# A change to a kernel

A Trainium2 kernel in raw Bass. Each change is traced through the code before it is run; then its result is given, and at the end why.

## The inputs

From the reference program:

~~~python
D_MODEL = 1024
BATCH = 1
SEQ = 1024
DEPTH = 1
DEC_BATCH = 1
DEC_SEQ = 64
PAST_LEN = 512
CHUNK = 64
Q_BLOCK = 128
N_MEM = 256
EPS = 1e-6
BRANCH_W = D_MODEL // 2
N_BRANCH = 3
SB_HEADS = 8
SB_DIM = BRANCH_W // SB_HEADS
SB_W = SB_HEADS * SB_DIM
GLA_HEADS = 4
GLA_DK = 64
GLA_DV = BRANCH_W // GLA_HEADS
GLA_K = GLA_HEADS * GLA_DK
GLA_V = GLA_HEADS * GLA_DV
GLA_RANK = 16
GLA_TAU = 16.0
MEM_HEADS = 4
MEM_DIM = BRANCH_W // MEM_HEADS
MEM_W = MEM_HEADS * MEM_DIM
SPLITS = (SB_W, SB_W, SB_W, GLA_K, GLA_K, GLA_V, GLA_RANK, GLA_V, MEM_W, N_BRANCH * D_MODEL)
IN_W = SB_W * 3 + GLA_K * 2 + GLA_V * 2 + GLA_RANK + MEM_W + N_BRANCH * D_MODEL
N_GROUPS = 4
EXPERTS_PER_GROUP = 8
N_EXPERTS = N_GROUPS * EXPERTS_PER_GROUP
TOP_K = 2
D_EXPERT = D_MODEL // 2
MOE_BLOCK = 128
kernel_name = 'hybrid_stream_sb_gla_hmoe_step'
~~~

The reference program's inputs, by name, type and shape:

~~~text
x_prompt: float32 [1, 1024, 1024]
x_sample: float32 [1, 64, 1024]
mem_prompt: float32 [1, 256, 1024]
cache_sb_k: float32 [1, 1, 512, 8, 64]
cache_sb_v: float32 [1, 1, 512, 8, 64]
state_gla: float32 [1, 1, 4, 64, 128]
cache_mem_k: float32 [1, 1, 256, 4, 128]
cache_mem_v: float32 [1, 1, 256, 4, 128]
norm_mix: float32 [1, 1024]
w_in: float32 [1, 1024, 6672]
w_gla_a2: float32 [1, 16, 256]
b_gla_a: float32 [1, 256]
gla_norm: float32 [1, 512]
norm_mem: float32 [1, 1024]
w_mem_kv: float32 [1, 1024, 1024]
w_branch: float32 [1, 3, 512, 1024]
w_out: float32 [1, 1024, 1024]
norm_ffn: float32 [1, 1024]
w_coarse: float32 [1, 1024, 4]
b_coarse: float32 [1, 4]
w_fine: float32 [1, 4, 1024, 8]
b_fine: float32 [1, 4, 8]
w_e_gate: float32 [1, 32, 1024, 512]
w_e_up: float32 [1, 32, 1024, 512]
w_e_down: float32 [1, 32, 512, 1024]
norm_final: float32 [1024]
~~~

## The kernel

This version passes the check below. Parts that the changes do not touch are left out, as marked.

~~~python
from contextlib import ExitStack
import concourse.bass as bass
from concourse import mybir
F32 = mybir.dt.float32
F32R = mybir.dt.float32r
BF16 = mybir.dt.bfloat16
I32 = mybir.dt.int32
U32 = mybir.dt.uint32
ACT = mybir.ActivationFunctionType
ALU = mybir.AluOpType
AX = mybir.AxisListType
P = 128
D = 1024
KC = D // P
SEQ, DEC = 1024, 64
T = SEQ + DEC
NT = 9
FULL = SEQ // P
# ... lines 19 to 22 left out
SBH, SBD = 8, 64
BW = 512
C_SQ, C_SK, C_SV = 0, 512, 1024
C_GQ, C_GK, C_GV = 1536, 1792, 2048
C_LR, C_GR, C_MQ, C_GT = 2560, 2576, 3088, 3600
RANK, TAU = 16, 16.0
# ... lines 29 to 33 left out
def rows_of(t):
    return P if t < FULL else DEC
class Stage(ExitStack):
# ... lines 37 to 40 left out
    def semaphore(self, name):
# ... lines 42 to 46 left out
def three_pass(nc, out, parts, opens=True, closes=True):
    for i, (wh, wl, xh, xl) in enumerate(parts):
        nc.tensor.matmul(out, wl, xh, start=(opens and i == 0), stop=False)
        nc.tensor.matmul(out, wh, xl, start=False, stop=False)
        last = nc.tensor.matmul(out, wh, xh, start=False, stop=(closes and i == len(parts) - 1))
    return last
def build(nc, io, stop_after=99):
# ... lines 54 to 57 left out
    w_in_k = w_in.rearrange("(k p) n -> p k n", p=P)
# ... lines 59 to 62 left out
    def at(name, shape, dt, off):
        uid[0] += 1
        return nc.alloc_sbuf_tensor_at(f"{name}_{uid[0]}", shape, dt, offset=BASE + off)
    BASE = 16512
    TW = T * 4
    XH, XL = 0, KC * TW
    OS = 2 * KC * TW
    OG, OM = OS + 4 * TW, OS + 8 * TW
    RING = OS + 12 * TW
    CON = RING + 9 * 4096
    R2 = CON + 4096
    END = 212800
    xhi = at("xhi", [P, KC, T], F32R, XH)
    xlo = at("xlo", [P, KC, T], F32R, XL)
# ... lines 77 to 85 left out
    glrT = at("glrT", [P, T], F32, R2)
    R3 = R2 + TW
    def sems(ctx, prefix, names):
        return [ctx.semaphore(f"{prefix}_{n}") for n in names.split()]
    HW = SBH // 2
    kTh = at("kTh", [P, HW, T], F32R, OG)
    kTl = at("kTl", [P, HW, T], F32R, OG + 4 * TW)
    vn = at("vn", [P, NT, BW], F32, OG + 8 * TW)
    Q0 = OG + 8 * TW + 18432
    qh = [at("qh", [P, T], F32R, Q0 + 2 * TW * i) for i in range(2)]
    ql = [at("ql", [P, T], F32R, Q0 + TW + 2 * TW * i) for i in range(2)]
    qbh = at("qbh", [P, P], F32R, R2 + 49152)
    qbl = at("qbl", [P, P], F32R, CON + 3360)
    assert Q0 + 4 * TW + 1024 <= CON
    whk = at("whk", [P, KC, BW], F32R, Q0)
    kn = at("kn", [P, BW], F32, Q0 + 16384)
    wrk = at("wrk", [P, KC, BW], F32, OS)
    wlk = at("wlk", [P, KC, BW], F32R, OS)
# ... lines 104 to 115 stand in the diff
    wlv = at("wlv", [P, KC, BW], F32R, R2 + 32768)
    ATT0, SUF0 = R2 + 16384, R2 + 32768
    attT = [at("attT", [P, 512], F32, SUF0 + off) for off in (4096, 10240, 12288, 14336)]
    over = at("over", [P, T - DEC], BF16, SUF0 + 8192)
    assert SUF0 + 16384 <= R2 + 49152
    vsh = [at("vsh", [P, 3, BW], F32, Q0 + 2 * TW), at("vsh", [P, 6, BW], F32, OS + TW)]
    cvsh = at("cvsh", [P, 4, P], F32, SUF0 + 6144)
    vcol = at("vcol", [P, HW, NT], F32, CON + 3200)
# ... lines 124 to 130 stand in the diff
    STEPS = [(7,), (6, 0), (3, "d"), (5, 1), (4, 2)]
    NS = len(STEPS)
    DSTEP = STEPS.index((3, "d"))
    steps = [(hp, xs) for hp in range(HW) for xs in STEPS]
    NR = len(steps)
# ... lines 136 to 145 left out
    blocks = [[(x, j) for x in xs for j in (range(nblk(x)) if x != "d" else ["cache", "own"])] for _, xs in steps]
    fills = [[b[0:2], b[2:4], b[4:5], b[5:6]] if has_d(t) else [b[i:i + 2] for i in range(0, 8, 2)] for t, b in enumerate(blocks)]
# ... lines 148 to 163 stand in the diff
        tb = own.enter_context(nc.psum_tensor("turned", [P, 1024], F32))
        mix = own.enter_context(nc.psum_tensor("mixed", [P, 1024], F32))
        half = lambda t, i: t[:, 512 * i:512 * i + 512]
        def extent(t, i):
            return (DEC, P) if has_d(t) and i == 3 else (P, 512)
        OBK, PQ = half(mix, 0), half(mix, 1)
# ... lines 170 to 178 stand in the diff
            ctx, "q", "wq_in ck_in cv_in qwh qwl qprod ckturned pahigh palow glrd qbuilt")
        scored, sdone, scanned, tfilled, tcopied, used, ocopied, overlaid = sems(
            ctx, "sb", "scored sdone scanned tfilled tcopied used ocopied overlaid")
        early_in, late_in, last_in, vcol_in, vdiffed, lastdiffed, cvdiffed, vlast, vzeroed = sems(
            ctx, "vd", "early_in late_in last_in vcol_in vdiffed lastdiffed cvdiffed vlast vzeroed")
        block = ctx.enter_context(nc.Block())
# ... lines 185 to 191 left out
        bycol = lambda ap: ap.rearrange("p (k t) -> p k t", k=4)
        @block.sync
        def _(sp):
# ... lines 195 to 198 left out
            def weights(dst, c0, sem):
                for c in range(4):
                    sp.dma_start(dst[:, 2 * c:2 * c + 2, :], w_in_k[:, 2 * c:2 * c + 2, c0:c0 + BW]).then_inc(sem[c], 16)
            def column(x):
                row = vout[x * P + P - 1:x * P + P, :] if x < FULL else vouts[DEC - 1:DEC, :]
                sp.wait_ge(vstored, 16 * x + 16) if x < FULL else sp.wait_ge(vlast, 16)
                with nc.allow_non_contiguous_dma(reason="one value row as a column"):
                    sp.dma_start(vcol[:, :, x], row.rearrange("o (h p) -> p (o h)", p=P)).then_inc(vcol_in, 16)
            def cache_load(hp):
                C = slice(hp * P, (hp + 1) * P)
                sp.dma_start(cvsh[:, 1:4, :], cvf[P - 1:4 * P - 1, C].rearrange("(b p) c -> p b c", p=P)).then_inc(cv_in, 16)
                sp.dma_start(cvsh[1:113, 0, :], cvf[0:112, C]).then_inc(cv_in, 16)
                sp.dma_start(cvsh[113:P, 0, :], cvf[112:P - 1, C]).then_inc(cv_in, 16)
            def shift(dst, j0, j1, sem):
                sp.dma_start(dst[1:113, :, :], vn[0:112, j0:j1, :]).then_inc(sem, 16)
                sp.dma_start(dst[113:P, :, :], vn[112:P - 1, j0:j1, :]).then_inc(sem, 16)
                i0 = max(j0, 1)
                sp.dma_start(dst[0:1, i0 - j0:, :], vn[P - 1:P, i0 - 1:j1 - 1, :]).then_inc(sem, 16)
# ... lines 217 to 221 left out
            for t in range(NT):
# ... lines 223 to 225 left out
                if t + 2 == NT:
                    sp.wait_ge(normed, NT)
                    sp.dma_start(wrq[0][:, :, :], w_in_k[:, :, C_SQ:C_SQ + P]).then_inc(wq_in, 16)
                    sp.dma_start(cks[:, :, :], ckd[:, :, 0:P]).then_inc(ck_in, 16)
                    sp.dma_start(cvs[:, :, :], cvd[:, :, 0:P]).then_inc(cv_in, 16)
                if t:
                    column(t - 1)
                sp.wait_ge(kcopied, t + 1)
                sp.dma_start(kout[t * P:t * P + P, :] if t < FULL else kouts[:, :], kn[0:r, :]).then_inc(kstored, 16)
# ... lines 235 to 237 left out
                sp.wait_ge(vcopied, t + 1)
                sp.dma_start(vout[t * P:t * P + P, :] if t < FULL else vouts[:, :],
                             vn[0:r, t, :]).then_inc(vstored if t < FULL else vlast, 16)
            last = vsh[1][:, 5, :]
            sp.dma_start(last[1:49, :], vn[0:48, FULL, :]).then_inc(last_in, 16)
            sp.dma_start(last[49:DEC, :], vn[48:DEC - 1, FULL, :]).then_inc(last_in, 16)
# ... lines 244 to 252 stand in the diff
            for hp in range(HW - 1):
                sp.wait_ge(used, NF * (NS * hp + DSTEP + 1))
                sp.dma_start(cks[:, :, :], ckd[:, :, (hp + 1) * P:(hp + 2) * P]).then_inc(ck_in, 16)
                sp.dma_start(cvs[:, :, :], cvd[:, :, (hp + 1) * P:(hp + 2) * P]).then_inc(cv_in, 16)
                cache_load(hp + 1)
                q_load(hp + 2)
            sp.wait_ge(kstored, 16 * NT)
# ... lines 260 to 266 stand in the diff
            q_load(HW + 1)
        @block.gpsimd
        def _(pool):
# ... lines 270 to 280 left out
            def cache_differ(hp):
                pool.wait_ge(cv_in, 64 * hp + 64)
                nc.gpsimd.tensor_tensor(cvs[:, :, :], cvsh[:, :, :], cvs[:, :, :], ALU.subtract).then_inc(cvdiffed, 1)
            pool.wait_ge(masks, 1)
# ... lines 285 to 289 left out
            last.then_inc(qbuilt, 1)
            pool.wait_ge(kcopied, NT)
            pool.drain()
            nc.gpsimd.memset(vsh[0][0:1, 0, :], 0.0).then_inc(vzeroed, 1)
            pool.wait_ge(vprod, NT)
# ... lines 295 to 303 left out
            nc.gpsimd.tensor_tensor(vn[0:DEC, FULL, :], shifted(FULL)[0:DEC, :], vn[0:DEC, FULL, :],
                                    ALU.subtract).then_inc(lastdiffed, 1)
# ... lines 306 to 308 left out
        def _(pe):
            def turn_x(t):
                r = rows_of(t)
                pe.wait_ge(normed, t + 1)
                for q in range(2):
                    if t:
                        pe.wait_ge(xlow, 2 * t - 1 + q)
                    for k in range(4):
                        kk = 4 * q + k
                        last = nc.tensor.transpose(half(zz[0], q)[:, k * P:k * P + r],
                                                   xn[0:r, kk * P:(kk + 1) * P], ident[0:r, 0:r])
                    last.then_inc(xturned, 1)
            def keep(count):
# ... lines 322 to 334 stand in the diff
                last.then_inc(prod, 1)
            def turn_k(t):
                r = rows_of(t)
                pe.wait_ge(kcopied, t + 1)
                if t:
                    pe.wait_ge(klow, t)
                for hp in range(HW):
                    last = nc.tensor.transpose(OBK[:, hp * P:hp * P + r], kn[0:r, hp * P:(hp + 1) * P], ident[0:r, 0:r])
                last.then_inc(kturned, 1)
            def free_pq(e):
                i = events.index(e)
                if i and events[i - 1] in nth:
                    pe.wait_ge(palow, nth[events[i - 1]] + 1)
                elif i:
                    pe.wait_ge(glrd, events[i - 1][2] + 1)
            def query(b, g, q):
                c0, n = GROUPS[g]
# ... lines 352 to 359 stand in the diff
                pe.wait_ge(ck_in, 16 * hp + 16)
                if hp:
                    free_pq(("c", hp, 0))
                else:
                    pe.wait_ge(vcopied, FULL)
                for b in range(4):
                    last = nc.tensor.transpose(ckbank(hp)[:, b * P:(b + 1) * P], cks[:, b, :], ident[:, :])
                last.then_inc(ckturned, 1)
            def score(t):
# ... lines 369 to 391 left out
                if has_d(t):
                    pe.wait_ge(qbuilt, 1)
                    pe.wait_ge(palow, max(nth["c", hp, 0], nth["q", hp, 2]) + 1)
                    for c in range(2):
                        out = zz[0][:, 512:1024] if c == 0 else zz[1][:, 448:512]
                        for i in range(3):
                            q = (qbl, qbh, qbh)[i][:, :]
                            k = (ckTh, ckTl, ckTh)[i][:, :] if c == 0 else (kTh, kTl, kTh)[i][:, hp, SEQ:T]
# ... lines 400 to 404 left out
            def turn(t, i):
                hp, xs = steps[t]
                f = NF * t + i
                bank = half(tb, i % 2)
# ... lines 409 to 414 stand in the diff
                        for b in range(4):
                            a = key0(t, "d", 0) + b * P
                            last = nc.tensor.transpose(bank[:, b * P:(b + 1) * P], src[:, a:a + P], ident[:, :])
                    elif j == "own":
                        a = key0(t, "d", 0) + PAST
                        last = nc.tensor.transpose(bank[0:DEC, 0:P], src[:, a:a + DEC], ident[:, :])
                    else:
                        for u in range(2):
                            a = key0(t, x, u) + j * P
                            o = m * 256 + u * P
                            last = nc.tensor.transpose(bank[:, o:o + P], src[:, a:a + P], ident[:, :])
                last.then_inc(tfilled, 1)
            def average(t, i):
                hp, xs = steps[t]
                src = attT[i]
# ... lines 430 to 469 left out
            K = lambda t: natural(t, whk, wlk, kwl, half(zz[1], t % 2), kcopied, kprod)
            V = lambda t: natural(t, whv, wlv, vwl, half(tb, t % 2), vcopied, vprod)
            for t in range(NT):
                K(t)
                if t + 1 < NT:
                    turn_x(t + 1)
# ... lines 476 to 482 stand in the diff
                query(0, 0, q)
            pe.wait_ge(masks, 1)
            pe.wait_ge(klow, NT)
            pe.wait_ge(vcopied, NT)
            for t in range(NR + 1):
                hp, i = t // NS, t % NS
                if t < NR:
                    if i < 3:
                        pe.wait_ge(palow, nth["q", hp, (2, 0, 1)[i]] + 1)
# ... lines 492 to 504 left out
        def _(act):
# ... lines 506 to 514 left out
                act.wait_ge(inverted, t + 1)
                nc.scalar.activation(stat[0:r, 2:3], stat[0:r, 1:2], ACT.Sqrt).then_inc(rooted, 1)
            def x_high(t):
# ... lines 518 to 523 stand in the diff
                act.wait_ge(sem[c], 16)
                nc.scalar.activation(dst[:, 2 * c:2 * c + 2, :], src[:, 2 * c:2 * c + 2, :], ACT.Copy).then_inc(done, 1)
            def k_copy(t):
                act.wait_ge(kprod, t + 1)
                if t:
# ... lines 529 to 544 stand in the diff
                if b < HW:
                    if b == 1:
                        act.wait_ge(vdiffed, FULL)
                    last = nc.scalar.activation(qh[b % 2][:, c0:c0 + n], PQ[:, 0:n], ACT.Copy, scale=SBD ** -0.5)
                    if g == 2:
                        if b:
                            act.wait_ge(scored, 2 * (NS * (b - 1) + DSTEP) + 2)
                        for u in range(2):
                            R = slice(64 * u, 64 * u + 64)
# ... lines 554 to 560 stand in the diff
            def rest(t):
                for u in range(2):
                    act.wait_ge(scored, 2 * t + u + 1)
# ... lines 564 to 566 left out
                    nc.scalar.activation(sfx[t % 2][:, o:o + w], zz[u][:, z0:z0 + w], ACT.Sigmoid, scale=-1.0).then_inc(sdone, 1)
            def evacuate(t, i):
# ... lines 569 to 573 left out
                nc.scalar.activation(attT[i][0:r, 0:w], half(tb, i % 2)[0:r, 0:w], ACT.Copy).then_inc(tcopied, 1)
# ... lines 575 to 592 left out
            for t in range(NT):
                k_copy(t)
                if t + 1 < NT:
                    x_high(t + 1)
                if t + 2 < NT:
                    square(t + 2)
# ... lines 599 to 605 stand in the diff
                    q_split(0)
            q_high(0, 0)
            for t in range(NR + 1):
                hp, i = t // NS, t % NS
                before, amid = slots[t]
# ... lines 611 to 613 left out
                else:
                    if t < NR:
# ... lines 616 to 620 left out
                high(amid)
                if t == 0:
                    q_split(1)
# ... lines 624 to 631 stand in the diff
                r = rows_of(t)
                ve.wait_ge(squared, t + 1)
                nc.vector.tensor_scalar(stat[0:r, 1:2], stat[0:r, 0:1], EPS, None, ALU.add)
# ... lines 635 to 639 left out
                nc.vector.scalar_tensor_tensor(out=xn[0:r, :], in0=xt[0:r, :], scalar=stat[0:r, 2:3], in1=gmix[0:r, :],
                                               op0=ALU.mult, op1=ALU.mult).then_inc(normed, 1)
            def x_low(t):
# ... lines 643 to 648 stand in the diff
            def w_low(dst, src, hi, c, high, done):
                ve.wait_ge(high, c + 1)
                nc.vector.tensor_tensor(dst[:, 2 * c:2 * c + 2, :], src[:, 2 * c:2 * c + 2, :],
                                        hi[:, 2 * c:2 * c + 2, :].bitcast(F32), ALU.subtract).then_inc(done, 1)
# ... lines 653 to 659 stand in the diff
                    ve.wait_ge(vstored, 16 * FULL)
                    ve.wait_ge(early_in, 48)
                elif j == 2:
                    ve.wait_ge(late_in, 48)
                nc.vector.tensor_tensor(vn[:, j, :], shifted(j), vn[:, j, :], ALU.subtract).then_inc(vdiffed, 1)
            def k_low(t):
                r = rows_of(t)
                ve.wait_ge(khigh, t + 1)
                nc.vector.tensor_tensor(kTl[:, :, t * P:t * P + r], bycol(OBK)[:, :, 0:r],
# ... lines 669 to 675 stand in the diff
                    ve.wait_ge(pahigh, nth["q", b, g] + 1)
                    last = nc.vector.scalar_tensor_tensor(out=ql[b % 2][:, c0:c0 + n], in0=PQ[:, 0:n], scalar=SBD ** -0.5,
                                                          in1=qh[b % 2][:, c0:c0 + n].bitcast(F32), op0=ALU.mult,
                                                          op1=ALU.subtract)
                    if g == 2:
                        for u in range(2):
                            R = slice(64 * u, 64 * u + 64)
                            last = nc.vector.scalar_tensor_tensor(out=qbl[R, R], in0=PQ[R, SEQ - c0:n], scalar=SBD ** -0.5,
                                                                  in1=qbh[R, R].bitcast(F32), op0=ALU.mult,
                                                                  op1=ALU.subtract)
                    last.then_inc(palow, 1)
            def c_low(hp):
                ve.wait_ge(pahigh, nth["c", hp, 0] + 1)
                nc.vector.tensor_tensor(ckTl[:, :], ckbank(hp), ckTh[:, :].bitcast(F32), ALU.subtract).then_inc(palow, 1)
# ... lines 690 to 721 left out
            nc.vector.tensor_copy(identb[:, :], ident[:, :]).then_inc(masks, 1)
# ... lines 723 to 734 left out
            for t in range(NT):
                if t + 1 < NT:
                    x_low(t + 1)
                if t + 2 < NT:
# ... lines 739 to 746 stand in the diff
                    q_split(0)
            for j in range(4):
# ... lines 749 to 751 left out
            for t in range(NR + 2):
                hp, i = t // NS, t % NS
                if t >= 2:
                    collect(t - 2)
                before, amid = slots[t] if t <= NR else ([], [])
# ... lines 757 to 759 left out
                else:
                    if t < NR:
                        scan(t, 0)
                    low(before)
                if t < NR:
                    scan(t, 1)
                low(amid)
                if t == 0:
# ... lines 768 to 775 stand in the diff
    units = [(b, g) for b, (kind, i) in enumerate(BLOCKS[:-1]) for g in range(1 if kind in ("mk", "mv") else 3)]
    first = {kind: units.index((b, 0)) for b, kind in enumerate(BLOCKS[:-1])}
# ... lines 778 to 784 left out
    assert f + 13824 <= CON
# ... lines 786 to 823 left out
    with ExitStack() as own, Stage(nc) as ctx:
        pj2, qk, ub, ob = [own.enter_context(nc.psum_tensor(n, [P, 1024], F32)) for n in ("gproj", "gpair", "gupd", "gout")]
        QB = [qk[:, 0:512], qk[:, 512:1024], ub[:, 0:512], ub[:, 512:1024], qk[:, 0:512]]
        TB, VB = ob[:, 0:512], [ob[:, 512:1024], qk[:, 512:1024], ub[:, 0:512]]
        half = lambda t, i: t[:, 512 * i:512 * i + 512]
        both = lambda t: t[:, :].rearrange("p (h c) -> p h c", h=2)
        ctx.held += [w2_in, biases, gains]
        consts, g_in0, g_in1, g_in2, g_high, g_low, projected, drained, ranked, shifted, ln_done, scanned, grown, \
            qd_ready, kd_ready, ke_ready, turned, copied, paired, masked, updated, advanced, attended, squared, summed, logd, \
            rooted, normed, siged, siled, stored, st_in = sems(
                ctx, "gl", "consts g_in0 g_in1 g_in2 g_high g_low projected drained ranked shifted ln_done scanned grown "
                "qd_ready kd_ready ke_ready turned copied paired masked updated advanced attended squared summed logd "
                "rooted normed siged siled stored st_in")
        row0, row1, mgain_in, msquared, mrooted, mnormed, mturned, mhigh, mlow, cache_in, scored, peaked, expd, scaled, \
            tturned, tcopied, outed, out_read, mstored = sems(
# ... lines 839 to 850 left out
        rbanks = [half(qk, 0), half(qk, 1), half(ub, 0)]
        @block.sync
        def _(sp):
            def load(b):
# ... lines 855 to 858 left out
                sp.dma_start(graw[b % 3][:, :, :], (wkv if kind in ("mk", "mv") else w_in_k)[:, :, c0:c0 + P]).then_inc(g_in[b % 3], 16)
# ... lines 860 to 918 left out
            pool.drain()
            pool.sem_inc(consts, 1)
# ... lines 921 to 931 stand in the diff
                memory = BLOCKS[b][0] in ("mk", "mv")
                c0, n = (0, NMEM) if memory else GROUPS[g]
                wh, wl = (ghi[b % 2], glo[b % 3]) if b else (whq, wlq)
# ... lines 935 to 940 left out
                high = (lambda k: mhi[k // 4][:, k % 4, :]) if memory else (lambda k: xhi[:, k, c0:c0 + n])
# ... lines 942 to 946 left out
            def turn(p, kind, g):
# ... lines 948 to 958 left out
                src = ke if kind == "k" else vT[(3 * (2 * p + "ab".index(kind)) + g) % 4]
# ... lines 960 to 965 left out
            def pair(p, t):
# ... lines 967 to 1037 left out
            def memory_head(h):
# ... lines 1039 to 1054 left out
                def weigh(g):
                    c0, n = WIDE[g]
                    pe.wait_ge(tcopied, 7 * h + [4, 6, 7][g])
                    src = mn if g < 2 else cm
# ... lines 1059 to 1148 left out
        def _(act):
            nc.scalar.preload_act_table_set("natural_log_exp_and_others")
            def w_high(b):
                act.wait_ge(g_in[b % 3], 16 * ((b - 1) // 3) + 16)
                nc.scalar.activation(ghi[b % 2][:, :, :], graw[b % 3][:, :, :], ACT.Copy).then_inc(g_high, 1)
            def drain(j):
# ... lines 1155 to 1186 left out
                nc.scalar.activation(dst, half(pj2, j % 2)[:, 0:n], ACT.Copy, scale=scale).then_inc(drained, 1)
# ... lines 1188 to 1242 left out
            def memory_high(t):
                for q in range(2):
                    act.wait_ge(mturned, 2 * t + q + 1)
                    nc.scalar.activation(mhi[q][:, :, t * P:(t + 1) * P], fours(QB[2 * t + q]), ACT.Copy).then_inc(mhigh, 1)
            def memory_head(h):
# ... lines 1248 to 1265 left out
                for g, (c0, n) in enumerate(WIDE):
                    act.wait_ge(outed, 3 * h + g + 1)
                    nc.scalar.activation(o_mem[:, h, c0:c0 + n], VB[g][:, 0:n], ACT.Copy).then_inc(out_read, 1)
# ... lines 1269 to 1309 left out
        def _(ve):
            nc.vector.memset(stat[:, 10:11], EPS)
            ve.drain()
            def w_low(b):
                ve.wait_ge(g_high, b)
                nc.vector.tensor_tensor(glo[b % 3][:, :, :], graw[b % 3][:, :, :], ghi[b % 2][:, :, :].bitcast(F32),
                                        ALU.subtract).then_inc(g_low, 1)
# ... lines 1317 to 1321 left out
            def scan(p):
# ... lines 1323 to 1328 left out
                nc.vector.tensor_tensor(blk(la[:, :]), blk(bs[:, :])[:, :, CH - 1:CH].to_broadcast([P, NCH, CH]),
                                        blk(bs[:, :]), ALU.subtract).then_inc(scanned, 1)
# ... lines 1331 to 1344 left out
            def copy(p, kind, g):
# ... lines 1346 to 1351 left out
                dst, src = ken if kind == "k" else gvn, half(ub, e % 2)
# ... lines 1353 to 1364 left out
            def advance(p, t):
# ... lines 1366 to 1370 left out
                for u in range(rows_of(t) // CH):
                    c = 2 * t + u
                    src, dst = (c, c + 1) if c < 16 else (17, 18)
                    ve.drain()
                    nc.vector.scalar_tensor_tensor(out=S[:, dst, :], in0=S[:, src, :], scalar=dec[:, p, c:c + 1],
                                                   in1=half(ub, u)[:, 0:P], op0=ALU.mult, op1=ALU.add).then_inc(advanced, 1)
# ... lines 1377 to 1425 left out
            def memory_low(t):
                for q in range(2):
                    ve.wait_ge(mhigh, 2 * t + q + 1)
                    nc.vector.tensor_tensor(mlo[q][:, :, t * P:(t + 1) * P], fours(QB[2 * t + q]),
                                            mhi[q][:, :, t * P:(t + 1) * P].bitcast(F32), ALU.subtract).then_inc(mlow, 1)
            def memory_head(h):
# ... lines 1432 to 1446 left out
                def turn(q):
                    ve.wait_ge(tturned, 7 * h + 3 + q)
                    n = 2 * P if q < 4 else DEC
                    src = TB.rearrange("p (m c) -> p m c", m=2)[:, :, 0:n]
                    nc.vector.tensor_copy(pT[:, :, 2 * q * P:2 * q * P + n], src).then_inc(tcopied, 1)
# ... lines 1452 to 1521 left out
    STEPS = 3 * KC
# ... lines 1523 to 1591 left out
    pair = at("pair", [P, NT, 2], F32, f + 3168)
# ... lines 1593 to 1597 left out
    which = [at("which", [P, 2, P], F32, OS + 49152 + 1024 * i) for i in range(2)]
# ... lines 1599 to 1605 left out
    RAW, HI = 8, 6
# ... lines 1607 to 1659 left out
    with Stage(nc) as ctx:
        g_in0, g_in1, b_in0, b_in1, g_high, g_low, b_high, b_low, o_high, o_low, projected, gated, branched, weighed, \
            merged, cleared = sems(ctx, "mx", "g_in0 g_in1 b_in0 b_in1 g_high g_low b_high b_low o_high o_low projected "
                                   "gated branched weighed merged cleared")
        wo_in = sems(ctx, "wo", "0 1 2 3 4 5 6 7")
        router_in, gain_in, wo_high, wo_low, x0, x1, thigh, tlow, mixed, hdone, sq_done, rooted, ndone, hturned, ncopied, \
            logged, picked, ranked, taken, placed, listed, filled, consts, kept0, kept1, expd, counted, found, again, halved, offset, gained, lastcopied, asked = sems(
# ... lines 1667 to 1669 left out
        named, f0, f1, xturned, xhigh, xlow, used, high, lowed, silued, multiplied, gturned, hhigh, hlow, emptied, s0, s1, lefthalf, halfout, \
            *loaded = sems(ctx, "x", "named f0 f1 xturned xhigh xlow used high lowed silued multiplied gturned hhigh hlow "
                           "emptied s0 s1 lefthalf halfout " + " ".join(f"l{i}" for i in range(RAW)))
        more_t, more_in, more_g, more_u, more_d, more_turned, more_copied, more_hidden, more_silued, more_mult, more_hturned, \
            more_hcopied, more_down, more_read, more_out, passed = sems(
                ctx, "o", "t in g u d turned copied hidden silued mult hturned hcopied down read out passed")
        norm_in, diagonal, summed, added, inverted, finished, returned, closed, written, part_sum, part_square, eps_added = sems(
# ... lines 1677 to 1707 left out
        def _(sp):
            for i in range(STEPS):
# ... lines 1710 to 1713 left out
                if i >= 2:
                    sp.dma_start(graw[i % 2][:, :, :], w_in_k[:, :, c0:c0 + P]).then_inc(g_in[i % 2], 16)
# ... lines 1716 to 1845 left out
        def _(pe):
# ... lines 1847 to 1856 left out
            def part(i):
                n, u = i // KC, i % 2
                pe.wait_ge(b_low, i + 1)
                pe.wait_ge(o_low, 4 * n + 4)
                for g, (c0, m) in enumerate(GROUPS):
                    if i:
                        pe.wait_ge(weighed, 3 * i - 2 + g)
                    three_pass(nc, bbanks[g][:, 0:m], [
                        (bhi[u][:, c, :], blo[u][:, c, :], ohi[:, c, c0:c0 + m], olo[n][:, c, c0:c0 + m])
                        for c in range(4)]).then_inc(branched, 1)
            def project(n, half, k0, k1):
# ... lines 1868 to 1877 left out
                for k in range(k0, k1):
                    if n == 0 and half == 0:
                        pe.wait_ge(wo_low, k + 1)
                    if n == FULL:
                        pair, out = tile_h[u][:, k, 0:2 * DEC], hbanks[u][half][:, :]
# ... lines 1883 to 1987 left out
            def up(n, kind, bank):
                if n:
                    pe.wait_ge(silued if kind == "g" else multiplied, n)
                for h in range(2):
# ... lines 1992 to 1994 left out
                    wh, wl = fours(hig[q % HI]), fours(low[q % RAW])
# ... lines 1996 to 2009 left out
            def down(n, h0=0, h1=2):
# ... lines 2011 to 2013 left out
                for h in range(h0, h1):
                    q = place["d", n, h]
                    pe.wait_ge(lowed, q + 1)
                    wh, wl = twos(hig[q % HI]), twos(low[q % RAW])
                    for c in range(2):
                        bank, cols = ([Z0, Z1] if n < NE - 1 else [PA, PB])[c], slice(c * 512, c * 512 + 512)
# ... lines 2020 to 2088 left out
        def _(act):
            def w_high(i):
                u = i % 2
                act.wait_ge(g_in[u], 16 * (i // 2))
                nc.scalar.activation(ghi[u][:, :, :], graw[u][:, :, :], ACT.Copy).then_inc(g_high, 1)
# ... lines 2094 to 2102 left out
            def sigmoid(i):
                for g, (c0, m) in enumerate(GROUPS):
# ... lines 2105 to 2108 left out
                    src = gbanks[g] if i else sg[g]
# ... lines 2110 to 2319 left out
        def _(ve):
# ... lines 2321 to 2558 left out
            def slots():
# ... lines 2560 to 2614 left out
            def add(t):
# ... lines 2616 to 2668 left out
    arrays, io = {}, {}
# ... lines 2670 to 2672 left out
        io[name] = nc.dram_tensor(f"in_{name}_dram", a.shape, _mybir.dt.from_np(a.dtype), kind="ExternalInput").ap()
# ... lines 2674 to 2678 left out
~~~

## The check

Each version is built for the chip and then run in the instruction-level simulator with its race detector on. The run must end, and the outputs must be finite and agree with the reference within bounds. A version can fail by a data race, a semaphore race, a deadlock, NaN or inf, wrong values, a read of memory that it has not written, or a refusal by the build. The simulator fills memory that was never written with NaN and refuses most reads of bytes that still belong to an earlier tile. The race detector takes semaphore waits and drains, with what follows from them, as order. Queue order serves between TensorE's matmuls and transposes, except in the row-tile case below; on another engine it does not order a compute instruction's write after an earlier compute instruction's read, whatever the distance. It also counts as data races, when nothing orders them, two engines on one PSUM bank and 32-partition quadrant, reads included; two matmuls from different row tiles of one tiling mode into one bank and quadrant; and two Pool instructions in which different Q7 cores both read or both write the same 16 partitions, the cores being counted from each operand's start partition. A wait on an engine's compute instruction covers its earlier compute instructions. Most reads of SBUF or PSUM bytes last written under another tensor's name are refused, padding included.

## Change 1, to the kernel above

~~~diff
--- before.py
+++ after.py
@@ -104,12 +104,15 @@
     gmix = at("gmix", [P, D], F32, R2)
     xn = at("xn", [P, D], F32, R2 + 4096)
     xt = at("xt", [P, D], F32, R2 + 8192)
+    xlast = at("xlast", [P, KC, P], F32R, R2 + 4096)
     cks = at("cks", [P, 4, P], F32, R2)
     cvs = at("cvs", [P, 4, P], F32, R2 + 2048)
     ckTh = at("ckTh", [P, 512], F32R, R2 + 4096)
     ckTl = at("ckTl", [P, 512], F32R, R2 + 6144)
     wrq = [at("wrq", [P, KC, P], F32, off) for off in (R2 + 8192, R2 + 32768)]
     wlq = at("wlq", [P, KC, P], F32R, R2 + 8192)
+    lraw = at("lraw", [P, KC, RANK], F32, R2 + 32768)
+    lpair = at("lpair", [P, KC + 3, 2 * RANK], F32R, R2 + 33280)
     whq = at("whq", [P, KC, P], F32R, R2 + 12288)
     whv = at("whv", [P, KC, BW], F32R, R2 + 16384)
     wrv = at("wrv", [P, KC, BW], F32, R2 + 32768)
@@ -124,7 +127,7 @@
     shifted = lambda j: vsh[j // 3 > 0][:, j - 3 * (j // 3 > 0), :]
     neverd = at("neverd", [P, DEC], BF16, CON + 2816)
     identb = at("identb", [P, P], BF16, CON + 2944)
-    w2c = [at("w2c", [RANK, P], F32, CON - 1024 + 512 * p) for p in range(2)]
+    w2c = [at("w2c", [2 * RANK, P], F32, CON - 1024 + 512 * p) for p in range(2)]
     bat = at("bat", [P, 2], F32, R2 + 49664)
     gnt = at("gnt", [P, 4], F32, R2 + 49696)
     w2_in, biases, gains = [nc.alloc_semaphore(name=f"gl_{n}") for n in ("w2_in", "biases", "gains")]
@@ -148,16 +151,16 @@
     NF = 4
     def part(b, g, q0, q1):
         return [("q", b, g, q) for q in range(q0, q1)]
-    slots = [(part(0, 1, 0, 2), part(0, 1, 2, 4)), ([], part(1, 0, 0, 2)), (part(1, 0, 2, 4), []),
+    slots = [(part(0, 1, 0, 4), [("c", 0, 0, 0)]), ([], part(1, 0, 0, 2)), (part(1, 0, 2, 4), []),
              (part(1, 2, 0, 2), part(1, 2, 2, 4)), (part(1, 1, 0, 2), part(1, 1, 2, 4))]
     for hp in range(1, HW - 1):
         b = hp + 1
         slots += [([("c", hp, 0, 0)], part(b, 0, 0, 2)), (part(b, 0, 2, 3), part(b, 0, 3, 4)), (part(b, 2, 0, 2), part(b, 2, 2, 4)),
                   (part(b, 1, 0, 1), part(b, 1, 1, 2)), (part(b, 1, 2, 3), part(b, 1, 3, 4))]
-    slots += [([("c", HW - 1, 0, 0)], part(HW, 0, 0, 2)), (part(HW, 0, 2, 3), part(HW, 0, 3, 4)), (part(HW, 1, 0, 1), part(HW, 1, 1, 2)),
-              ([], part(HW, 1, 2, 3)), ([], part(HW, 1, 3, 4)), (part(HW, 2, 0, 3), part(HW, 2, 3, 4))]
+    slots += [([("c", HW - 1, 0, 0)], part(HW, 0, 0, 2)), ([], part(HW, 0, 2, 4)), (part(HW, 1, 0, 1), part(HW, 1, 1, 2)),
+              ([], part(HW, 1, 2, 3)), ([], part(HW, 1, 3, 4)), (part(HW, 2, 0, 4), [])]
     ends = lambda slot: [e[:3] for e in slot if e[0] == "c" or e[3] == 3]
-    events = [("q", 0, 2), ("c", 0, 0), ("q", 0, 0)] + [e for pair in slots for slot in pair for e in ends(slot)]
+    events = [("q", 0, 2), ("q", 0, 0)] + [e for pair in slots for slot in pair for e in ends(slot)]
     nth = {e: i for i, e in enumerate(e for e in events if e[:2] != ("q", HW))}
     with ExitStack() as own, Stage(nc) as ctx:
         zz = [own.enter_context(nc.psum_tensor(f"scores{i}", [P, 1024], F32)) for i in range(2)]
@@ -170,9 +173,9 @@
         ckbank = lambda hp: PQ if hp else half(tb, 1)
         place_in_block = lambda b, g: ([1, 2, 0] if b == 0 else [0, 2, 1] if b < HW else [0, 1, 2])[g]
         gain_in, x_in, const, squared, inverted, rooted, normed, xturned, xhigh, xlow, kwh, kwl, vwh, vwl, \
-            kprod, vprod, kcopied, vcopied, kturned, khigh, klow, kstored, vstored, masks = sems(
+            kprod, vprod, kcopied, vcopied, kturned, khigh, klow, kstored, vstored, masks, halved = sems(
                 ctx, "kv", "gain_in x_in const squared inverted rooted normed xturned xhigh xlow kwh kwl vwh vwl kprod vprod "
-                "kcopied vcopied kturned khigh klow kstored vstored masks")
+                "kcopied vcopied kturned khigh klow kstored vstored masks halved")
         wk_in = sems(ctx, "wk", "0 1 2 3")
         wv_in = sems(ctx, "wv", "0 1 2 3")
         wq_in, ck_in, cv_in, qwh, qwl, qprod, ckturned, pahigh, palow, glrd, qbuilt = sems(
@@ -244,9 +247,15 @@
             sp.dma_start(last[0:1, :], cvf[PAST - 1:PAST, :]).then_inc(last_in, 16)
             cache_load(0)
             def q_load(b):
-                c0 = C_SQ + b * P if b < HW else C_LR if b == HW else C_GQ
-                sp.wait_ge(qwl, b)
-                sp.dma_start(wrq[1][:, :, :], w_in_k[:, :, c0:c0 + P]).then_inc(wq_in, 16)
+                c0 = C_SQ + b * P if b < HW else C_GQ
+                if b <= HW:
+                    sp.wait_ge(qwl, b)
+                else:
+                    sp.wait_ge(qprod, 3 * HW)
+                if b == HW:
+                    sp.dma_start(lraw[:, :, :], w_in_k[:, :, C_LR:C_LR + RANK]).then_inc(wq_in, 16)
+                else:
+                    sp.dma_start(wrq[b < HW][:, :, :], w_in_k[:, :, c0:c0 + P]).then_inc(wq_in, 16)
             sp.wait_ge(vprod, NT)
             q_load(1)
             column(FULL)
@@ -260,7 +269,9 @@
             sp.wait_ge(vstored, 16 * FULL)
             sp.wait_ge(vlast, 16)
             for p in range(2):
-                sp.dma_start(w2c[p][:, :], io["w_gla_a2"][0, :, p * P:(p + 1) * P]).then_inc(w2_in, 16)
+                for copy in range(2):
+                    sp.dma_start(w2c[p][RANK * copy:RANK * copy + RANK, :],
+                                 io["w_gla_a2"][0, :, p * P:(p + 1) * P]).then_inc(w2_in, 16)
             with nc.allow_non_contiguous_dma(reason="a few hundred scalars, once"):
                 sp.dma_start(bat[:, :], io["b_gla_a"][0, :].rearrange("(h p) -> p h", p=P)).then_inc(biases, 16)
                 sp.dma_start(gnt[:, :], io["gla_norm"][0, :].rearrange("(h p) -> p h", p=P)).then_inc(gains, 16)
@@ -322,13 +333,17 @@
                 for _ in range(count):
                     nc.tensor.transpose(OBK[:, 0:P], ident[:, :], ident[:, :])
             def natural(t, wh, wl, split, bank, copied, prod):
-                c0 = min(t * P, T - P)
+                c0 = t * P
                 pe.wait_ge(xlow, 2 * t + 2)
                 if t >= 2:
                     pe.wait_ge(copied, t - 1)
                 for k in range(KC):
                     if t == 0 and k % 2 == 0:
                         pe.wait_ge(split, k // 2 + 1)
+                    if t == FULL:
+                        nc.tensor.matmul(bank, xlast[:, k, :], wl[:, k, :], start=(k == 0), stop=False)
+                        last = nc.tensor.matmul(bank, xlast[:, k, :], wh[:, k, :], start=False, stop=(k == KC - 1))
+                        continue
                     nc.tensor.matmul(bank, xhi[:, k, c0:c0 + P], wl[:, k, :], start=(k == 0), stop=False)
                     nc.tensor.matmul(bank, xlo[:, k, c0:c0 + P], wh[:, k, :], start=False, stop=False)
                     last = nc.tensor.matmul(bank, xhi[:, k, c0:c0 + P], wh[:, k, :], start=False, stop=(k == KC - 1))
@@ -352,8 +367,13 @@
                 if q == 0:
                     pe.wait_ge(qwl, b + 1)
                     free_pq(("q", b, g))
-                last = three_pass(nc, PQ[:, 0:n], [(whq[:, k, :], wlq[:, k, :], xhi[:, k, c0:c0 + n], xlo[:, k, c0:c0 + n])
-                                                   for k in range(2 * q, 2 * q + 2)], q == 0, q == 3)
+                for k in range(2 * q, 2 * q + 2) if b == HW else []:
+                    w = lpair[:, k:k + 4, :].rearrange("p k c -> p (k c)")
+                    nc.tensor.matmul(PQ[:, 0:n], w, xlo[:, k, c0:c0 + n], start=(k == 0), stop=False)
+                    last = nc.tensor.matmul(PQ[:, 0:n], w, xhi[:, k, c0:c0 + n], start=False, stop=(k == KC - 1))
+                if b < HW:
+                    last = three_pass(nc, PQ[:, 0:n], [(whq[:, k, :], wlq[:, k, :], xhi[:, k, c0:c0 + n], xlo[:, k, c0:c0 + n])
+                                                       for k in range(2 * q, 2 * q + 2)], q == 0, q == 3)
                 if q == 3:
                     last.then_inc(qprod, 1)
             def turn_cache(hp):
@@ -409,6 +429,8 @@
                 if f >= 2:
                     pe.wait_ge(tcopied, f - 1)
                 pe.wait_ge(scanned, scans_upto(t))
+                if t == 0 and i == 1:
+                    pe.wait_ge(palow, nth["c", 0, 0] + 1)
                 src = sfx[t % 2]
                 for m, (x, j) in enumerate(fills[t][i]):
                     if j == "cache":
@@ -476,7 +498,6 @@
                 else:
                     for q in range(4):
                         query(0, 2, q)
-                    turn_cache(0)
                 V(t)
                 turn_k(t)
             for q in range(4):
@@ -518,6 +539,8 @@
                 r = rows_of(t)
                 for q in range(2):
                     act.wait_ge(xturned, 2 * t + q + 1)
+                    if t == FULL:
+                        nc.scalar.activation(xlast[:, 4 * q:4 * q + 4, 0:DEC], bycol(half(zz[0], q))[:, :, 0:DEC], ACT.Copy)
                     nc.scalar.activation(xhi[:, 4 * q:4 * q + 4, t * P:t * P + r], bycol(half(zz[0], q))[:, :, 0:r],
                                          ACT.Copy).then_inc(xhigh, 1)
             def w_high(dst, src, sem, c, done):
@@ -529,16 +552,23 @@
                     act.wait_ge(kturned, t)
                     act.wait_ge(kstored, 16 * t)
                 src = half(zz[1], t % 2)
-                nc.scalar.activation(kn[0:rows_of(t), :], src if t < FULL else src[P - DEC:P, :], ACT.Copy).then_inc(kcopied, 1)
+                nc.scalar.activation(kn[0:rows_of(t), :], src if t < FULL else src[P - DEC:P, :],
+                                     ACT.Copy).then_inc(kcopied if t < FULL else halved, 1)
+            def v_half():
+                act.wait_ge(vprod, NT)
+                nc.scalar.activation(vn[0:DEC, FULL, :], half(tb, FULL % 2)[P - DEC:P, :], ACT.Copy).then_inc(halved, 1)
             def k_high(t):
                 r = rows_of(t)
                 act.wait_ge(kturned, t + 1)
                 nc.scalar.activation(kTh[:, :, t * P:t * P + r], bycol(OBK)[:, :, 0:r], ACT.Copy).then_inc(khigh, 1)
             def q_split(b):
                 act.wait_ge(wq_in, 16 * b + 16)
+                if b == HW:
+                    nc.scalar.activation(lpair[:, 0:KC, 0:RANK], lraw[:, :, :], ACT.Copy).then_inc(qwh, 1)
+                    return
                 if b:
-                    act.wait_ge(qprod, 3 * b)
-                nc.scalar.activation(whq[:, :, :], wrq[b > 0][:, :, :], ACT.Copy).then_inc(qwh, 1)
+                    act.wait_ge(qprod, 3 * min(b, HW))
+                nc.scalar.activation(whq[:, :, :], wrq[0 < b < HW][:, :, :], ACT.Copy).then_inc(qwh, 1)
             def q_high(b, g):
                 c0, n = GROUPS[g]
                 act.wait_ge(qprod, 3 * b + place_in_block(b, g) + 1)
@@ -554,7 +584,7 @@
                             last = nc.scalar.activation(qbh[R, R], PQ[R, SEQ - c0:n], ACT.Copy, scale=SBD ** -0.5)
                     last.then_inc(pahigh, 1)
                 else:
-                    nc.scalar.activation(glrT[:, c0:c0 + n], PQ[:, 0:n], ACT.Copy).then_inc(glrd, 1)
+                    nc.scalar.activation(glrT[0:2 * RANK, c0:c0 + n], PQ[0:2 * RANK, 0:n], ACT.Copy).then_inc(glrd, 1)
             def c_high(hp):
                 act.wait_ge(ckturned, hp + 1)
                 nc.scalar.activation(ckTh[:, :], ckbank(hp), ACT.Copy).then_inc(pahigh, 1)
@@ -599,7 +629,7 @@
                     root(t + 2)
                 if t + 1 == NT:
                     q_high(0, 2)
-                    c_high(0)
+                    v_half()
                     nc.scalar.preload_act_table_set("sigmoid_and_others")
                 k_high(t)
                 if t + 2 == NT:
@@ -624,8 +654,8 @@
                 if t:
                     evacuate(t - 1, 2)
                     evacuate(t - 1, 3)
-                if i == NS - 1 and hp + 2 <= HW or t == NR:
-                    q_split(hp + 2 if t < NR else HW + 1)
+                if i == NS - 1 and hp + 2 <= HW or t == NS * (HW - 1) + 1:
+                    q_split(hp + 2)
         @block.vector
         def _(ve):
             def invert(t):
@@ -643,6 +673,9 @@
                 r = rows_of(t)
                 for q in range(2):
                     ve.wait_ge(xhigh, 2 * t + q + 1)
+                    if t == FULL:
+                        nc.vector.tensor_tensor(xlast[:, 4 * q:4 * q + 4, DEC:P], bycol(half(zz[0], q))[:, :, 0:DEC],
+                                                xhi[:, 4 * q:4 * q + 4, SEQ:T].bitcast(F32), ALU.subtract)
                     nc.vector.tensor_tensor(xlo[:, 4 * q:4 * q + 4, t * P:t * P + r], bycol(half(zz[0], q))[:, :, 0:r],
                                             xhi[:, 4 * q:4 * q + 4, t * P:t * P + r].bitcast(F32),
                                             ALU.subtract).then_inc(xlow, 1)
@@ -653,7 +686,14 @@
             def v_copy(t):
                 ve.wait_ge(vprod, t + 1)
                 src = half(tb, t % 2)
-                nc.vector.tensor_copy(vn[0:rows_of(t), t, :], src if t < FULL else src[P - DEC:P, :]).then_inc(vcopied, 1)
+                if t < FULL:
+                    nc.vector.tensor_copy(vn[:, t, :], src).then_inc(vcopied, 1)
+                else:
+                    ve.wait_ge(halved, 2)
+                    nc.vector.tensor_tensor(vn[0:DEC, t, :], src[0:DEC, :], vn[0:DEC, t, :], ALU.add).then_inc(vcopied, 1)
+            def k_join():
+                ve.wait_ge(halved, 1)
+                nc.vector.tensor_tensor(kn[0:DEC, :], half(zz[1], FULL % 2)[0:DEC, :], kn[0:DEC, :], ALU.add).then_inc(kcopied, 1)
             def differ(j):
                 if j == 0:
                     ve.wait_ge(vzeroed, 1)
@@ -669,7 +709,11 @@
                                         kTh[:, :, t * P:t * P + r].bitcast(F32), ALU.subtract).then_inc(klow, 1)
             def q_split(b):
                 ve.wait_ge(qwh, b + 1)
-                nc.vector.tensor_tensor(wlq[:, :, :], wrq[b > 0][:, :, :], whq[:, :, :].bitcast(F32), ALU.subtract).then_inc(qwl, 1)
+                if b == HW:
+                    nc.vector.tensor_tensor(lpair[:, 0:KC, RANK:2 * RANK], lraw[:, :, :], lpair[:, 0:KC, 0:RANK].bitcast(F32),
+                                            ALU.subtract).then_inc(qwl, 1)
+                    return
+                nc.vector.tensor_tensor(wlq[:, :, :], wrq[0 < b < HW][:, :, :], whq[:, :, :].bitcast(F32), ALU.subtract).then_inc(qwl, 1)
             def q_low(b, g):
                 c0, n = GROUPS[g]
                 if b < HW:
@@ -739,8 +783,8 @@
                     invert(t + 2)
                     norm(t + 2)
                 if t + 1 == NT:
+                    k_join()
                     q_low(0, 2)
-                    c_low(0)
                 v_copy(t)
                 k_low(t)
                 if t + 2 == NT:
@@ -768,8 +812,8 @@
                     q_split(1)
                     for j in range(5, FULL):
                         differ(j)
-                if i == NS - 1 and hp + 2 <= HW or t == NR:
-                    q_split(hp + 2 if t < NR else HW + 1)
+                if i == NS - 1 and hp + 2 <= HW or t == NS * (HW - 1) + 1:
+                    q_split(hp + 2)
     BLOCKS = [("q", 0), ("k", 0), ("v", 0), ("v", 1), ("q", 1), ("k", 1), ("v", 2), ("v", 3), ("r", 0), ("r", 1), ("r", 2), ("r", 3)]
     BLOCKS += [(kind, h) for h in range(4) for kind in ("mq", "mk", "mv")] + [("gate", 0), ("gate", 1)]
     COLS = {"q": C_GQ, "k": C_GK, "v": C_GV, "r": C_GR, "mq": C_MQ, "mk": 0, "mv": BW, "gate": C_GT}
@@ -921,11 +965,11 @@
         @block.tensor
         def _(pe):
             def rank(p):
-                pe.wait_ge(w2_in, 32)
+                pe.wait_ge(w2_in, 64)
                 if p:
                     pe.wait_ge(shifted, p)
                 for g, (c0, n) in enumerate(WIDE):
-                    last = nc.tensor.matmul(rbanks[g][:, 0:n], w2c[p][:, :], glrT[0:RANK, c0:c0 + n], start=True, stop=True)
+                    last = nc.tensor.matmul(rbanks[g][:, 0:n], w2c[p][:, :], glrT[0:2 * RANK, c0:c0 + n], start=True, stop=True)
                 last.then_inc(ranked, 1)
             def unit(j, k0=0, k1=KC):
                 b, g = units[j]
~~~

### Trace

1. The hunks, in order.
 - Names: `xlast` over `xn`; `lraw` (R2+32768, 512 B) and `lpair` (R2+33280, 8+3 rows of 32 fp32, 1408 B) over `wrq[1]`; `w2c` grows to 32 partitions.
 - `slots`/`events`: ("c",0,0) moves from the prologue to slot 0.
 - New semaphore `halved`.
 - `q_load`: b=4 loads `lraw`, b=5 loads `wrq[0]` after `qprod` 12.
 - `w2c` loaded twice per p, `w2_in` total 64.
 - `natural`: tile 8 uses `xlast`, two matmuls per k.
 - `query`: b=4 uses `lpair[:, k:k+4, :]`, two matmuls per k.
 - `turn`: wait on `palow` at t=0, i=1. `turn_cache(0)`, `c_high(0)` and `c_low(0)` leave the prologue.
 - `x_high`/`x_low` fill `xlast`; `k_copy`, `v_half`, `k_join`, `v_copy` join the two halves of tile 8.
 - `q_split`: b=4 fills `lpair`; b=5 runs at t=16. `glrT` drain and `rank` use 32 rows.

2. `xlast` over `xn`. Does ScalarE overwrite `xn` while `turn_x(8)` still reads it? `x_high(8)`, q=0, waits `xturned` 17 and writes `xlast[:, 0:4]`, bytes 0 to 2048 of the region; the first four transposes read xn columns 0..511, the same bytes, and are finished at 17. For q=1, `xturned` is 18 and the bytes are 2048 to 4096. The halves match exactly. VectorE writes columns 64..127 after `xhigh` 17 and 18. All of `xlast` is thus written, 8 rows by 128 columns. `natural(8)` waits `xlow` 18; each `xlow` increment follows VectorE's `xlast` write and a wait on `xhigh`, which follows ScalarE's. Closed.

3. Tile 8 values. Output rows 0..63 are hi·(wl+wh), rows 64..127 are lo·(wl+wh); their sum adds only a lo·wl term. `k_copy(8)` moves rows 64..127 to `kn[0:64]` and raises `halved` to 1; `k_join` waits 1 and adds `zz[1]` half 0, rows 0..63, raising `kcopied` to 9. `v_half` waits `vprod` 9, raises `halved` to 2; `v_copy(8)` waits 2. Two engines on one bank are kept apart by these waits. Each VectorE add has one PSUM input, legal by the Trainium skill's PSUM page.

4. Can the prologue lock? TensorE at t=8: K(8), query(0,2), V(8), `turn_k(8)`. ScalarE: `k_copy(8)`, `q_high(0,2)`, `v_half`, `k_high`. VectorE: `k_join`, `q_low(0,2)`, `v_copy`. V(8) needs `vcopied` 7, raised in earlier trips; `turn_k(8)` needs `kcopied` 9, raised by `k_join` from K(8). No cycle.

5. Moved cache turn. `nth` is now q(0,2)=0, q(0,0)=1, q(0,1)=2, c(0,0)=3, then b=1. `turn_cache(0)` waits `vcopied` 8 and writes `half(tb,1)`, last read by `v_copy(7)`, the eighth increment. `turn(0,1)` writes that bank too and waits `palow` 4, i.e. `c_low(0)`. `ckTh`/`ckTl` overlay `xlast`: `c_high(0)` waits `ckturned` 1, raised after TensorE's tile-8 matmuls, which complete in program order. The first use of ckTh is step t=2, with its `palow` wait. Closed.

6. `lraw`. `q_load(4)` waits `qwl` 4, so VectorE has read `wrq[1]` for b=3, and ScalarE's read precedes it through `qwh`. `wq_in` reaches 80; `q_split(4)` waits 16·4+16 = 80. The b=4 ScalarE copy writes `lpair[:, 0:8, 0:16]`, VectorE writes `lpair[:, 0:8, 16:32]` after `qwh` 5 and raises `qwl` to 5. Operand spans: lraw 32768..33280, lpair 33280..34688 relative to R2, disjoint.

7. Who writes the rest of `lpair`? The declaration is `[P, KC + 3, 2 * RANK]`, 11 rows. The read is `w = lpair[:, k:k + 4, :]`, for k = 0..7:
 - k=0: rows 0..3, written.
 - k=4: rows 4..7, written.
 - k=5: rows 5..8; row 8 is outside `0:KC`.
 - k=7: rows 7..10; rows 8, 9, 10 are all outside.
 The name is new in this diff, so every mention of it is printed: the declaration, the matmuls' read, the two writes with `0:KC`, and VectorE's read of `lpair[:, 0:KC, 0:RANK]` in the second of them. No memset and no DMA touches rows 8..10.

8. What do those bytes hold? Rows 8..10 lie at R2+33280+1024 = R2+34304 up to R2+34688. `wrq[1]` spans R2+32768..R2+36864, and its DMAs for b = 1, 2, 3 covered the range under that name. No printed overlay later rewrites it: the `attT` buffers begin at SUF0+4096 = R2+36864. The content is finite stale weight data, so the suspicion is whether it matters. Numerically it would not: the extra rows feed stationary columns 32..127 only, and the drain takes `PQ[0:2 * RANK]`. But the matmul still reads a 128-column stationary operand, and the check refuses a matmul's read of bytes last written under another tensor's name, padding included. Row 8 at k=5, in `query(4, 0, 2)`, is such a read; no semaphore changes it.

9. `query(4, …)` is issued from slot 15 on (hp=3), inside the first block, so every schedule reaches it.

10. Remaining places. `q_load(5)` and `q_split(5)` use `wrq[0]`, the bytes of `wlq`, after `qprod` 12, when the b=0..3 matmuls are finished. `wq_in` 96 matches. `q_split(5)` at t=16 follows the last b=3 part in slot 14. `w2_in` is raised 4 times by 16, and `rank` waits 64. `glrT[0:32]` is drained and read at 32 rows, the two w2 copies summing the hi and lo parts. These close.

11. Weighing: orders, banks and counts hold in the traced places. The one fault is certain on every schedule: `lpair` rows 8..10 are read by the k=5 to k=7 matmuls without having been written under that name. The forecast is a refused read of another tensor's bytes, before any output can be compared.

Verdict before the run: it reads memory that it has not written, or goes out of bounds (chance of passing: 5 in 100).

### Result

The version failed with a semaphore race.

~~~text
SemaphoreRace: Activation (I-3038) waits for semaphore $136 q_wq_in >= 80, which can be met by SP (I-233) (incremented it to 80) and also by SP (I-244) (incremented it to 96): on hardware the wait may pass after either.
~~~

## Trying a fix

ScalarE's wait for `wq_in` 80 is `q_split(4)`, meant to count the `lraw` load, I-233. I-244, which makes 96, is `q_load(5)`. Its new branch waits only for `qprod` 12, raised by the b=3 matmuls. That orders the 96 after neither ScalarE's wait nor the landing of `lraw`, so part of the count could come from the wrong load. The `else` of `if b <= HW` dropped the old `qwl` wait and set this off. The repair orders `q_load(5)` after the wait: `qwl` 5 follows `qwh` 5, which follows it. `qprod` 12 stays, for `wlq` under `wrq[0]`. Step 7's gap is mended too: `lpair` rows 8 to 10 are read at k=5 to 7 but never written, so ScalarE fills them before `qwh`.

~~~diff
--- before.py
+++ after.py
@@ -249,7 +249,6 @@
             def q_load(b):
                 c0 = C_SQ + b * P if b < HW else C_GQ
-                if b <= HW:
-                    sp.wait_ge(qwl, b)
-                else:
+                sp.wait_ge(qwl, b)
+                if b > HW:
                     sp.wait_ge(qprod, 3 * HW)
                 if b == HW:
@@ -565,4 +564,6 @@
                 act.wait_ge(wq_in, 16 * b + 16)
                 if b == HW:
+                    for c in range(2):
+                        nc.scalar.activation(lpair[:, KC:KC + 3, RANK * c:RANK * c + RANK], lraw[:, 0:3, :], ACT.Copy)
                     nc.scalar.activation(lpair[:, 0:KC, 0:RANK], lraw[:, :, :], ACT.Copy).then_inc(qwh, 1)
                     return
~~~

The increment to 96 now follows ScalarE's wait for 80. No cycle arises: `qwl` 5 comes from the splits at t=14, while `q_split(5)` first needs 96 at t=16. The padding copies touch bytes disjoint from the other `lpair` writes, precede `qwh` 5, and feed only output rows that are not drained. Counts and space stay the same. The remaining risk is another fault hidden by this one, in the moved cache turn or in left-out lines. Chance of passing: 83 in 100.

The patched version passed the check.

The run confirms that the patched version passes the check; it was not run on a chip. The patch cures the fault. It gives up the overlap of the `q_load(5)` transfer with the work from `qprod` 12 to `qwl` 5. `qprod` 12 is now redundant but harmless: `q_high(3, 1)` waits for it before `q_split(4)`. No run tested the padding copies alone, so their need is not proven.

## Why change 1 failed

The deciding rule: an increment that a wait did not count is safe when it is ordered after that wait, or after the increments that the wait counted. Before the change every `q_load(b)` had the first order through `sp.wait_ge(qwl, b)`.

The Trainium skill's DMA page agrees that with two DMAs in flight on one semaphore, early engine completions of the later one can fill the count. A chip could thus read `lraw` before it has landed. How likely that is was not run.

The trace in hindsight. Step 10 went wrong with "These close", and step 6, whose statements are true, stopped short. Step 6 rested on "`q_split(4)` waits 16·4+16 = 80" and step 10 on "`wq_in` 96 matches". Both checked that the totals agree, and neither asked whether the next increment is ordered after the earlier wait. Tracing `qprod` 12 back to `qwl` 4 and not to `qwl` 5 would have shown it, from the printed `q_load`, `query` and `q_split`. Step 11's "orders, banks and counts hold" falls with them, and so do its "The one fault" and its forecast of a refused read, since the run reported a semaphore race.

The second suspicion, rows 8 to 10 of `lpair` never written under that name, was not what the run reported; whether it would have been refused next was not run. The patched version does not have it: it fills `lpair[:, KC:KC + 3, ...]` from `lraw`.

To carry over. When a change swaps the wait that guards a DMA for another one, check that the new wait still follows every earlier wait on the semaphore that this DMA raises, or the increments which that wait counted, besides checking that the buffer is free.
